# A change to a kernel

A Trainium2 kernel in raw Bass. Each change is traced through the code before it is run; then its result is given, and at the end why.

## The inputs

From the reference program:

~~~python
D_MODEL = 1024
BATCH = 1
SEQ = 256
DEPTH = 1
HEAD_DIM = 64
SWA_HEADS = 4
SWA_KV_HEADS = 2
SWA_WINDOW = 128
SWA_BLOCK = 128
MOBA_HEADS = 4
MOBA_BLOCK = 256
MOBA_TOPK = 3
MOBA_QCHUNK = 64
DN_HEADS = 4
DN_HEAD_DIM = 128
DN_CONV = 4
DN_CHUNK = 64
D_FF = 2816
FFN_CONV = 3
NORM_EPS = 1e-6
NEG_INF = -1e30
SWA_Q = SWA_HEADS * HEAD_DIM
SWA_KV = SWA_KV_HEADS * HEAD_DIM
MOBA_W = MOBA_HEADS * HEAD_DIM
DN_W = DN_HEADS * DN_HEAD_DIM
MIX_WIDTH = SWA_Q + MOBA_W + DN_W
IN_SPLIT_SIZES = (SWA_Q, SWA_KV, SWA_KV, MOBA_W, MOBA_W, MOBA_W, 3 * DN_W, DN_W, DN_HEADS, DN_HEADS)
IN_WIDTH = SWA_Q + 2 * SWA_KV + 3 * MOBA_W + 4 * DN_W + 2 * DN_HEADS
DEPTH_2 = 2
CHUNK = 64
N_A = DEPTH_2 // 2
N_B = DEPTH_2 - N_A
GMLP_BLOCK = 128
GATE_DIM = 2 * D_MODEL
A_GROUPS = 8
A_GROUP_DIM = GATE_DIM // A_GROUPS
B_HEADS = 8
QK_NOPE = 128
QK_ROPE = 64
V_HEAD = 128
Q_LORA = 384
KV_LORA = 256
ROPE_THETA = 10000.0
Q_BLOCK = 128
D_FF_2 = 4 * D_MODEL
EPS = 1e-6
def setup_inputs(seed=0):
    out = dict(first_inputs(seed))
    for name, value in second_inputs(seed + 1).items():
        if name != "x":
            out[name + "_2"] = value
    return out
def setup_inputs(seed=0):
    import zlib
    import numpy as np
    out = dict(_drawn_inputs(seed))
    spreads = {}
    factors = {'ffn_conv_b': 3.253,
     'a_ln_v_g_2': 7.473,
     'a_ln_v_b_2': 8.0,
     'b_q_norm_g_2': 8.0,
     'kv_src_norm_g_2': 7.498,
     'kv_a_norm_g_2': 6.149}
    for name, (base, spread) in spreads.items():
        noise = np.random.default_rng([zlib.crc32(name.encode()), seed]).standard_normal(out[name].shape)
        drawn = base * np.exp(spread * noise) if base else spread * noise
        out[name] = __import__('jax').numpy.asarray(drawn.astype(out[name].dtype))
    for name, factor in factors.items():
        out[name] = (out[name] * factor).astype(out[name].dtype)
    return out
~~~

## The kernel

This version passes the check below. Parts that the changes do not touch are left out, as marked.

~~~python
import math
from contextlib import ExitStack
import concourse.bass as bass
from concourse import mybir
ALU = mybir.AluOpType
ACT = mybir.ActivationFunctionType
F32 = mybir.dt.float32
F32R = mybir.dt.float32r
I32 = mybir.dt.int32
AX_X = mybir.AxisListType.X
P = 128
S = 256
# ... lines 13 to 25 left out
NH = 4
DN = 128
CH = 64
# ... lines 29 to 44 left out
T_ID, T_TRI, T_BLK, T_NEG, T_LEV = 0, 128, 256, 384, 512
# ... lines 46 to 49 left out
def build(nc, I, out, stages):
    ctx = ExitStack()
    with ctx:
# ... lines 53 to 68 left out
        ident = sb("ident", [P, P])
# ... lines 70 to 74 left out
        banks = ctx.enter_context(nc.psum_tensor("ps", [P, 8, 512], F32))
        ps = [banks[:, b, :] for b in range(8)]
        W, ACC = ps[:4], ps[4:]
# ... lines 78 to 233 left out
        def features(o, w, c, act, k, wait=None):
# ... lines 235 to 239 left out
        def tokens(o, w, c, act, k, tb, wait=None):
# ... lines 241 to 260 left out
        def start_act_dmas(act):
            act.dma_start(ident[:], I["table"][:, T_ID:T_ID + P]).then_inc(id_in, 16)
# ... lines 263 to 280 left out
        def start_pe(pe):
            pe.wait_ge(par_in, 16 * 10)
            pe.wait_ge(par_ok, 1)
            pe.transpose(W[3][:, 0:109], pstage[0:109, 0, :], ident[0:109, 0:109])
            pe.transpose(W[3][:, 109:197], pstage[0:88, 1, :], ident[0:88, 0:88])
            pe.transpose(W[3][:, 197:285], pstage[0:88, 2, :], ident[0:88, 0:88]).then_inc(par_tr, 1)
        def gain_pe(pe):
            pe.wait_ge(id_in, 16)
            pe.wait_ge(g_in, 16)
            pe.transpose(W[3][:, 0:KT], pstage[0:KT, 0, :], ident[0:KT, 0:KT]).then_inc(par_tr, 1)
        def gain_act(act):
            act.wait_ge(par_tr, 1)
            nc.scalar.copy(par[:, 0:KT], W[3][:, 0:KT]).then_inc(par_ok, 1)
        def start_act(act):
            act.wait_ge(par_tr, 2)
            nc.scalar.copy(par[:, KT:NPAR], W[3][:, KT:NPAR]).then_inc(par_ok, 1)
            act.wait_ge(par_ok, 2)
        def warm(pe, n, x=ident[:]):
# ... lines 299 to 387 left out
        def norm_hi(act, n, gain, tiles=range(KT)):
# ... lines 389 to 392 left out
            for t in tiles:
# ... lines 394 to 397 left out
                if gain is None:
                    nc.scalar.copy(hT_hi[:, t, :], turned(n, t)).then_inc(n_hi, 1)
# ... lines 400 to 434 left out
        def turn_pe(pe, n, h, tb):
            pe.wait_ge(x_done, 4 * (n - 1) + (2 * tb + h if n in AFTER_POST else 2 * h + tb) + 1)
            for t in range(4 * h, 4 * h + 4):
# ... lines 438 to 441 left out
                mm = pe.transpose(turned(n, t)[:, tb * P:(tb + 1) * P], X[:, tb, t * P:(t + 1) * P], ident[:])
                if tb:
                    mm.then_inc(n_tr, 1)
        def norm_pe(pe, n, after_post):
# ... lines 446 to 448 left out
            for tb in range(TB):
# ... lines 450 to 452 left out
                for t in (0, 4, 1, 5, 2, 6, 3, 7):
                    if n and tb == 0 and 0 < t < 4 and not after_post:
                        pe.wait_ge(x_done, 4 * (n - 1) + t + 1)
                    mm = pe.transpose(turned(n, t)[:, tb * P:(tb + 1) * P], XN[:, tb, t * P:(t + 1) * P], ident[:])
# ... lines 457 to 461 left out
        def block_turn(pe, n, h, tb):
            pe.wait_ge(x_done, 4 * (n - 1) + 2 * tb + h + 1)
            for i in range(8 * h + 4 * tb, 8 * h + 4 * tb + 4):
# ... lines 465 to 469 left out
                pe.transpose(block_at(i), X[:, tb, t * P:(t + 1) * P], ident[:]).then_inc(n_tr, 1)
# ... lines 471 to 570 left out
        def up(o, u, wait=None):
# ... lines 572 to 610 left out
        def row_pe(bank, col):
            for tb in range(TB):
                mm = nc.tensor.matmul(bank[:, tb * P:(tb + 1) * P], col[:, tb:tb + 1].to_broadcast([P, P]), ident[:],
# ... lines 614 to 693 left out
        def plain_act(act, f, per, func, n, extra=None):
            def step(j, m, u, i):
# ... lines 696 to 702 left out
                nc.scalar.copy(act_hi[:, m, :], act_f[:, m, :]).then_inc(f.hi, 1)
# ... lines 704 to 768 left out
        def mlp_act(act, f, n, extra=None):
            def step(j, m, u, i):
# ... lines 771 to 776 left out
                else:
                    act.wait_ge(f.f, f.base + j)
                    nc.scalar.copy(tiles2(act_tmp, m % 3), banks[:, b:b + 2, S:2 * S]).then_inc(f.t, 1)
# ... lines 780 to 782 left out
                nc.scalar.copy(act_hi[:, m % 3, :], act_f[:, m % 3, :]).then_inc(f.hi, 1)
# ... lines 784 to 866 left out
        def ffn_act(act, f):
            def step(j, m, u, i):
                first = isinstance(j, int) and j == 0
                for half in range(2):
                    if not first:
                        act.wait_ge(unit_used, u + half + 1 + i * PERIOD)
                        act.wait_ge(f.f, j)
                        nc.scalar.copy(tiles2(act_tmp, 2 * m + half), banks[:, 2 * half:2 * half + 2, S:2 * S]).then_inc(f.e, 1)
# ... lines 875 to 883 left out
                nc.scalar.copy(act_hi[:, m, :], act_f[:, m, :]).then_inc(f.hi, 1)
                if not first:
                    split_hi(act, u + 5, i)
            def ending(j, m, u):
# ... lines 888 to 901 left out
                for t in range(PAIR):
                    c = slice(t * S, (t + 1) * S)
                    act.wait_ge(f.f, j + 1 + t)
                    nc.scalar.copy(act_hi[:, m, c], g[:, c]).then_inc(f.hi, 1)
            act.wait_ge(par_ok, 2)
            act.wait_ge(row_ps, 1)
            nc.scalar.copy(rrow, ACC[3][:, 0:S]).then_inc(row_sb, 1)
# ... lines 909 to 911 left out
        def ffn_dve(dve, f):
            def step(j, m, u, i):
                first = isinstance(j, int) and j == 0
                for half in range(2):
                    bank, y = scaled[:, 2 * m + half, :], act_tmp[:, 2 * m + half, :]
# ... lines 917 to 927 left out
                    for back, done in ((1, f.c1), (2, f.c2)):
                        for t in range(PAIR):
# ... lines 930 to 934 left out
                            nc.vector.scalar_tensor_tensor(ys, bank[:, t * S:(t + 1) * S - back],
                                                           conv_taps(j, half, t, 2 - back), ys, ALU.mult,
                                                           ALU.add).then_inc(done, 1)
# ... lines 938 to 948 left out
            def ending(j, m, u):
# ... lines 950 to 958 left out
                def taps(half, t):
                    dve.wait_ge(f.t, j * 4 + 2 * half + t + 1)
                    for back, done in ((1, f.c1), (2, f.c2)):
# ... lines 962 to 964 left out
                        nc.vector.scalar_tensor_tensor(ys, z[:, half, t * S:(t + 1) * S - back], conv_taps(j, half, t, 2 - back),
                                                       ys, ALU.mult, ALU.add).then_inc(done, 1)
# ... lines 967 to 1058 left out
        def spatial_pe(pe):
            pe.wait_ge(s_in, 48)
            pe.wait_ge(r_t, 2)
            for g in range(4, GG):
                pe.transpose(ACC[g // 2 - 2][:, S + g % 2 * P:S + (g % 2 + 1) * P], wsr[:, g, :], ident[:])
            pe.wait_ge(r_t, 3)
            for g in range(4):
                tr = pe.transpose(ACC[2][:, g * P:(g + 1) * P], wsr[:, g, :], ident[:])
            tr.then_inc(s_wt, 1)
        def spatial_rows_pe(pe):
            pe.wait_ge(r_t, 4)
            pe.transpose(ACC[3][:, S:S + 2 * GT], lnr[0:2 * GT, :], ident[0:2 * GT, 0:2 * GT])
        def spatial_act(act):
            nc.scalar.copy(lnp, ACC[3][:, S:S + 2 * GT]).then_inc(s_ws, 1)
        def spatial_dve(dve):
# ... lines 1074 to 1079 left out
            nc.vector.memset(wsT[CH:P, :, 0:CH], 0.0).then_inc(s_wz, 1)
# ... lines 1081 to 1155 left out
        def gmlp_act(act, n, f):
            u0 = first_unit["gmlp"]
            act.wait_ge(n_rstd, TB * n + TB)
            for q in range(4):
                split_hi(act, u0 + 2 * q + 3)
                if q == 3:
                    act.wait_ge(row_ps, 2)
                    nc.scalar.copy(rrow, ACC[0][:, 0:S]).then_inc(row_sb, 1)
# ... lines 1164 to 1257 left out
        def at_turn(pe, gr):
# ... lines 1259 to 1261 left out
            for kb in range(gr.tb + 1):
                for h in range(NH):
                    tr = pe.transpose(turn_bank(gr, kb)[:, h * P:(h + 1) * P], pr[:, h, kb * P:(kb + 1) * P], ident[:])
                tr.then_inc(a_t, 1)
        def at_out(pe, gr):
            pe.wait_ge(a_pt, gr.nb0 + gr.tb + 1)
            if gr.g >= 2:
                pe.wait_ge(a_ol, gr.g - 1)
            for h in range(NH):
                o = gr.where["psum"](out_bank(gr), h)
                for kb in range(gr.tb + 1):
                    mm = nc.tensor.matmul(o, gr.v(h, kb), PT[:, kb, h, :], start=kb == 0, stop=kb == gr.tb)
            mm.then_inc(a_o, 1)
        def at_max(dve, gr, behind_scores=None):
# ... lines 1276 to 1278 left out
            for b in range(2):
                hs = gr.heads[b]
                dve.wait_ge(a_s, gr.ns0 + b + 1)
                bank = gr.banks[0][b][:, 0:2 * gr.n].rearrange("p (h k) -> p h k", k=gr.n)
                nc.vector.scalar_tensor_tensor(pr[:, hs, :], bank, gr.scale, gr.bias(hs), ALU.mult,
# ... lines 1284 to 1315 left out
        def at_copy(act, gr):
            if gr.g >= 1:
                act.wait_ge(a_o, gr.g)
            for kb in range(gr.tb + 1):
                act.wait_ge(a_t, gr.nb0 + kb + 1)
                nc.scalar.copy(PT[:, kb, :, :], turn_bank(gr, kb)[:].rearrange("p (h q) -> p h q", h=NH)).then_inc(a_pt, 1)
        def at_hi(act, gr):
            act.wait_ge(a_o, gr.g + 1)
            dst, src = gr.where["out"](hT_hi, out_bank(gr))
            nc.scalar.copy(dst, src).then_inc(a_oh, 1)
# ... lines 1326 to 1330 left out
        def at_keep(act, gr, x):
            act.wait_ge(a_o, gr.g + 1)
            dst, src = gr.where["out"](x, out_bank(gr))
            nc.scalar.copy(dst, src).then_inc(a_ol, 1)
# ... lines 1335 to 1360 left out
        Q_BANKS = ((W[2], W[3]), (ACC[0], ACC[1]), (ACC[2], W[0]), (ACC[3], W[2]))
# ... lines 1362 to 1365 left out
        def mla_groups():
            out = []
            for hg in range(2):
                for tb in range(TB):
# ... lines 1370 to 1381 left out
                    where = {"psum": lambda bank, h: bank[:, h * P:(h + 1) * P],
                             "out": lambda x, bank, tb=tb, hg=hg: (x[:, hg * NH:(hg + 1) * NH, tb * P:(tb + 1) * P],
                                                                   bank[:].rearrange("p (h q) -> p h q", h=NH))}
# ... lines 1385 to 1401 left out
        def sums_pe(bank, sq, k):
            for tb in range(TB):
                for t in range(k):
                    mm = nc.tensor.matmul(bank[:, tb * 8:(tb + 1) * 8], sq[:, t, tb * P:(tb + 1) * P], onec[:],
# ... lines 1406 to 1430 left out
        def mla_pe(pe, n, gs):
# ... lines 1432 to 1479 left out
            at_out(pe, gs[0])
# ... lines 1481 to 1487 left out
            at_out(pe, gs[1])
# ... lines 1489 to 1497 left out
            at_out(pe, gs[2])
            at_turn(pe, gs[3])
            down_tb(u0 + 10, acts[1], 1, True)
            at_out(pe, gs[3])
# ... lines 1502 to 1508 left out
        def mla_act(act, n, gs):
# ... lines 1510 to 1521 left out
            nc.scalar.copy(rkv, W[3][:, 0:S]).then_inc(row_sb, 1)
# ... lines 1523 to 1530 left out
            def queries(g):
                act.wait_ge(unit_used, u0 + (5, 6, 8, 9)[g])
                nc.scalar.copy(qnT[:, 2 * g:2 * g + 2, :], Q_BANKS[g][0][:].rearrange("p (h s) -> p h s", h=2)).then_inc(m_qn, 1)
# ... lines 1534 to 1536 left out
            nc.scalar.copy(kpe[0:ROPE, 0, :], W[1][0:ROPE, 0:S])
            nc.scalar.copy(kpe[ROPE:P, 1, :], W[1][ROPE:P, 0:S])
# ... lines 1539 to 1569 left out
        def angles_dve(dve, j):
            sgn, inv = mtab[:, S + 1:S + 2], mtab[:, S:S + 1]
            def left(r, k, quarter):
                return [lambda: nc.vector.scalar_tensor_tensor(r, k, -C1, ang, ALU.mult, ALU.add),
                        lambda: nc.vector.scalar_tensor_tensor(r, k, -C2, r, ALU.mult, ALU.add),
                        lambda: nc.vector.scalar_tensor_tensor(r, k, -C3, r, ALU.mult, ALU.add),
                        lambda: nc.vector.tensor_scalar(r, r, quarter, 3.1415925, ALU.add, ALU.min),
# ... lines 1577 to 1601 left out
        def mla_dve(dve, n, gs):
# ... lines 1603 to 1606 left out
            def rope_crossed(g):
                bank, b = Q_BANKS[g][1], ropet[:, 2 * (g % 2) + 1, :]
# ... lines 1609 to 1611 left out
                for c in range(0, P, ROPE // 2):
                    src, to = slice(c, c + ROPE // 2), slice(c ^ ROPE // 2, (c ^ ROPE // 2) + ROPE // 2)
                    nc.vector.tensor_tensor(b[to], bank[src, 0:S], sinT[src], ALU.mult).then_inc(m_rp, 1)
            def rope_sum(g):
                bank = Q_BANKS[g][1]
                a, b = ropet[:, 2 * (g % 2), :], ropet[:, 2 * (g % 2) + 1, :]
                nc.vector.tensor_tensor(a, bank[:, 0:S], cosT, ALU.mult).then_inc(m_rp, 1)
# ... lines 1619 to 1626 left out
            def latent_lo(dst, bank, t, gain, done):
                dve.wait_ge(m_chi, done)
                nc.vector.scalar_tensor_tensor(dst[1][:, t, :], bank, par[:, gain + t:gain + t + 1],
# ... lines 1630 to 1666 left out
            rope_sum(2)
            rope(3)
            split_lo(dve, u0 + 9)
            at_lo(dve, gs[0])
            at_max(dve, gs[2])
            at_lo(dve, gs[1])
            at_recip(dve, gs[2])
            at_max(dve, gs[3])
            split_lo(dve, u0 + 10)
            at_recip(dve, gs[3])
            split_lo(dve, u0 + 11)
            at_lo(dve, gs[2])
            split_lo(dve, u0 + 12)
            at_lo(dve, gs[3])
            split_lo(dve, u0 + 13)
        cut = cutter()
        qaT = cut(2, S)
        kaZ = cut(2, S)
        va = cut(TB, P)
        qbT = cut(2, S)
        kbZ = cut(NH, S)
        vb = cut(TB, S)
        qT, kT, vT = cut(NH, S), cut(NH, S), cut(NH, S)
        zs = cut(TB, NH * DN)
        ktok, vtok, kbg = cut(G8, P), cut(G8, P), cut(G8, P)
        Lm, Em, Dm, Ym = (cut(G8, P) for _ in range(4))
        msk = cut(3 + LEVELS, P)
        oT = cut(4, S)
        St = act_f[:, 2, :].rearrange("p (h e) -> p h e", h=NH)
        kdec = vT.rearrange("p h s -> p (h s)").rearrange("p (g d) -> p g d", g=G8)
        sqT = XN[:, 0, :].rearrange("p (h s) -> p h s", s=S)
        un, wTm, orow, At = Dm, Lm, Lm, Ym
        EM = rows[:].rearrange("p (g e) -> p g e", g=G8)
        osq = kbg
        eG = act_tmp[:, 1, :].rearrange("p (h e) -> p h e", h=NH)
        alibi = XN[:].rearrange("p a b -> p (a b)").rearrange("p (k h s) -> p k h s", k=2, h=NH)
        dd = sb("dd", [P, 260])
        dnr = sb("dnr", [P, DN])
        at_dd = [0]
        def small(*shape):
            n = math.prod(shape)
            v = dd[:, at_dd[0]:at_dd[0] + n]
            at_dd[0] += n
            return v.rearrange("p (a b) -> p a b", a=shape[0]) if len(shape) > 1 else v
        sinkb, alog, dtb = small(NH), small(NH), small(NH)
        ba = small(TB, 8)
        tt, ab, e1, e2, l2, be1, beta, spl, graw = (small(TB, NH) for _ in range(9))
        ea = small(NH)
        gcl = small(2, G8)
        eg, egd, egl, bg = (small(G8) for _ in range(4))
        ss, sse, ri = small(G8), small(G8), small(G8)
        oss, ose, ori, qeps = small(G8), small(G8), small(G8), small(G8)
        e_p, d_t, d_c, d_si, a_split = (sem(f"d_{x}") for x in ("ep", "t", "c", "si", "as"))
        d_in, d_al = sem("d_in"), sem("d_al")
        d_ab, d_ex, d_gm, d_gc, d_es, d_ch = (sem(f"d_{x}") for x in ("ab", "ex", "gm", "gc", "es", "ch"))
        d_kr, d_sq, d_ss, d_ri, d_kt, d_t2, d_kn = (sem(f"d_{x}") for x in ("kr", "sq", "ss", "ri", "kt", "t2", "kn"))
        d_kd, d_di, d_ed, d_kk, d_la = (sem(f"d_{x}") for x in ("kd", "di", "ed", "kk", "la"))
        v_o, v_y, v_m, v_e, v_u, v_d, v_dc = (sem(f"v_{x}") for x in ("o", "y", "m", "e", "u", "d", "dc"))
        d_vr, d_vt, d_qk, d_qa, d_qd, d_at, d_ac = (sem(f"d_{x}") for x in ("vr", "vt", "qk", "qa", "qd", "at", "ac"))
        u_p, u_c = sem("u_p"), sem("u_c")
        c_w, c_v, c_k, c_s, c_o = (sem(f"c_{x}") for x in ("w", "v", "k", "s", "o"))
        f_sq, f_ss, f_se, f_ri, f_o, f_tr, f_hi, f_lo, f_zd = (sem(f"f_{x}") for x in ("sq", "ss", "se", "ri", "o", "tr", "hi", "lo", "zd"))
        def four(bank):
            return bank[:].rearrange("p (h e) -> p h e", h=NH)
        def per_head(x, tb, n=P):
            return x[:, tb * NH:(tb + 1) * NH].unsqueeze(2).to_broadcast([P, NH, n])
        def gs_(tb):
            return slice(tb * NH, (tb + 1) * NH)
        def heads(tb):
            return [(h, tb * NH + h, slice(h * P, (h + 1) * P)) for h in range(NH)]
        def level_mask(lv):
            if lv == 0:
                return msk[:, 3, :].unsqueeze(1).to_broadcast([P, NH, P])
            return msk[:, 3 + lv, 0:CH].unsqueeze(1).to_broadcast([P, NH, CH])
        dm = Dm.rearrange("p g e -> p (g e)")
        Dc = dm[:, 0:512].rearrange("p (t e) -> p t e", t=NH)
        Ec = dm[:, 512:1024].rearrange("p (g e) -> p g e", g=G8)
        Yc = Ym[:, 0:4, :].rearrange("p g e -> p (g e)").rearrange("p (c t e) -> p c t e", c=2, t=NH)
        HALF = (slice(0, CH), slice(CH, P))
        TILES = [(t, c, j) for t in range(NH) for c, j in ((0, 0), (1, 1), (0, 1), (1, 0))]
        def quarter(bank):
            return bank[:, 0:NH * CH].rearrange("p (t e) -> p t e", t=NH)
        def mix_groups():
            out = []
            for kind in (1, 0):
                for tb in range(TB):
                    def q(h, tb=tb, kind=kind):
                        t = h // 2 if kind else h % 2
                        return [(qbT if kind else qaT)[:, t, tb * P:(tb + 1) * P]]
                    def k(h, tb=tb, kind=kind):
                        return [(kbZ[:, h, 0:(tb + 1) * P] if kind else kaZ[:, h // 2, 0:(tb + 1) * P])]
                    def v(h, kb, kind=kind):
                        return vb[:, kb, h * HD:(h + 1) * HD] if kind else va[:, kb, h // 2 * HD:(h // 2 + 1) * HD]
                    def bias(hs, tb=tb, kind=kind):
                        return alibi[:, kind, hs, (1 - tb) * P:S]
                    where = {"psum": lambda bank, h: bank[h % 2 * HD:(h % 2 + 1) * HD, h // 2 * P:(h // 2 + 1) * P],
                             "out": lambda x, bank, tb=tb, kind=kind: (x[:, 2 * kind:2 * kind + 2, tb * P:(tb + 1) * P],
                                                                       bank[:, 0:S].rearrange("p (t q) -> p t q", t=2))}
                    gr = add_group(Group(tb, q, k, v, HD ** -0.5, bias, None if kind else sinkb, where, 1))
                    gr.banks = ((ps[6], ps[7]), (ps[6], ps[7]), ps[7])
                    gr.heads = (slice(0, NH, 2), slice(1, NH, 2)) if kind else (slice(0, 2), slice(2, 4))
                    out.append(gr)
            return out
        LAST = LEVELS
        QB, K0, K1, ZB, KB, VB, KAVA, QA, V0, V1, Q0, Q1, Z1, O0 = range(14)
        CONVS = ((K0, ps[1], kT, 0, 4), (K1, ps[0], kT, 2, 6), (V0, ps[1], vT, 0, 8), (V1, ps[0], vT, 2, 10),
                 (Q0, ps[1], qT, 0, 0), (Q1, ps[0], qT, 2, 2))
        KEYS = (ps[4], ps[5])
        YE = (ps[2], ps[3])
        DT = (ps[4], ps[5])
        def mix_pool(pool, n):
            start_norm_pool(pool)
            pool.wait_ge(landed[ZB % RAW], landed_at[ZB])
            pool.dma_start(msk, I["table"][:, T_TRI:T_MLA].rearrange("p (a b) -> p a b", b=P)).then_inc(d_in, 16)
            pool.dma_start(sinkb, I["swa_sinks"][0].partition_broadcast(P)).then_inc(d_in, 16)
            pool.dma_start(alog, I["dn_a_log"][0].partition_broadcast(P)).then_inc(d_in, 16)
            pool.dma_start(dtb, I["dn_dt_bias"][0].partition_broadcast(P)).then_inc(d_in, 16)
            pool.dma_start(dnr[:], I["dn_norm"][0].partition_broadcast(P)).then_inc(d_in, 16)
            pool.wait_ge(landed[VB % RAW], landed_at[VB])
            pool.wait_ge(n_tr, n_tr_count[n] + 4)
            pool.dma_start(alibi, I["alibi"].rearrange("p (k h s) -> p k h s", k=2, h=NH)).then_inc(d_al, 16)
            pool.wait_ge(d_ss, 2)
            nc.gpsimd.tensor_scalar(sse, ss, EPS, None, ALU.add).then_inc(d_ri, 1)
            pool.wait_ge(d_ri, 1)
            nc.gpsimd.tensor_tensor(ri, sse, mhalf[:, 0:G8], ALU.pow).then_inc(d_ri, 1)
            spatial_loads(pool, mix_gs)
            pool.wait_ge(d_qa, 2)
            rows_load(pool, 0, post_rows["mix"])
            for tb in range(TB):
                pool.wait_ge(f_se, tb + 1)
                nc.gpsimd.tensor_tensor(ori[:, gs_(tb)], ose[:, gs_(tb)], mhalf[:, 0:NH], ALU.pow).then_inc(f_ri, 1)
        def mix_pe(pe, n, ready, gs):
            u0 = first_unit["mix"]
            def unit_in(k):
                pe.wait_ge(lo_ready, u0 + k + 1)
            def feature_half(k, bank, t):
                if t == 0:
                    unit_in(k)
                mm = features(bank[:, t * S:(t + 1) * S], weights(u0 + k, KT), slice(t * P, (t + 1) * P), HT, KT)
                if t:
                    mm.then_inc(unit_used, 1)
            def token_half(k, bank, tb):
                if tb == 0:
                    unit_in(k)
                mm = tokens(bank[:, tb * UC:(tb + 1) * UC], weights(u0 + k, KT), slice(0, UC), HT, KT, tb)
                if tb:
                    mm.then_inc(unit_used, 1)
            def rows_out(bank, x, tb, done):
                for h in range(NH):
                    tr = pe.transpose(bank[:, h * P:(h + 1) * P], x[:, h, tb * P:(tb + 1) * P], ident[:])
                tr.then_inc(done, 1)
            def turn(bank, x, tb, done):
                for h, g, hs in heads(tb):
                    tr = pe.transpose(bank[:, hs], x[:, g, :], ident[:])
                tr.then_inc(done, 1)
            def products(bank, a, b, tb, done):
                for h, g, hs in heads(tb):
                    mm = nc.tensor.matmul(bank[:, hs], a[:, g, :], b[:, g, :], start=True, stop=True)
                mm.then_inc(done, 1)
            up_by_tile(pe, ps[0], u0 + QB, ready)
            start_pe(pe)
            up_by_tile(pe, ps[1], u0 + K0, None)
            unit_in(K1)
            pe.wait_ge(e_p, 1)
            up(ps[0], u0 + K1)
            unit_in(ZB)
            pe.wait_ge(par_ok, 2)
            for tb in range(TB):
                mm = tokens(ps[2 + tb][:, 0:UC + 8], weights(u0 + ZB, KT), slice(0, UC + 8), HT, KT, tb)
            mm.then_inc(unit_used, 1)
            pe.wait_ge(d_si, 2)
            for tb in range(TB):
                rows_out(KEYS[tb], kT, tb, d_kr)
            unit_in(KB)
            pe.wait_ge(d_c, 6)
            up(ps[1], u0 + KB)
            pe.wait_ge(d_c, 12)
            token_half(VB, ps[0], 0)
            pe.wait_ge(e_p, 2)
            pe.wait_ge(d_in, 80)
            pe.wait_ge(d_ab, 2)
            gr = graw.rearrange("p a b -> p (a b)")
            nc.tensor.matmul(ps[2][:, 0:G8], msk[:, 0, :], gr, start=True, stop=True)
            nc.tensor.matmul(ps[2][:, G8:2 * G8], msk[:, 1, :], gr, start=True, stop=True).then_inc(d_gm, 1)
            token_half(VB, ps[0], 1)
            for tb in range(TB):
                if tb:
                    pe.wait_ge(d_gc, 1)
                for h, g, hs in heads(tb):
                    mm = nc.tensor.matmul(ps[3 - tb][:, hs], gr[:, g:g + 1].to_broadcast([P, P]), msk[:, 0, :], start=True, stop=True)
                mm.then_inc(d_gm, 1)
            for tb in range(TB):
                pe.wait_ge(d_kt, tb + 1)
                turn(KEYS[tb], ktok, tb, d_t2)
            pe.wait_ge(e_p, 3)
            at_scores(pe, gs[0])
            unit_in(KAVA)
            features(ps[1][:, 0:S], weights(u0 + KAVA, KT), slice(0, P), HT, KT)
            for tb in range(TB):
                mm = tokens(ps[1][:, S + tb * P:S + (tb + 1) * P], weights(u0 + KAVA, KT), slice(P, 2 * P), HT, KT, tb)
            mm.then_inc(unit_used, 1)
            for tb in range(TB):
                pe.wait_ge(d_kn, tb + 1)
                for h, g, hs in heads(tb):
                    kn = kT[:, h, tb * P:(tb + 1) * P]
                    mm = nc.tensor.matmul(KEYS[tb][:, hs], kn, kn, start=True, stop=True)
                mm.then_inc(d_kk, 1)
            at_turn(pe, gs[0])
            unit_in(QA)
            pe.wait_ge(e_p, 4)
            up(ps[0], u0 + QA)
            at_out(pe, gs[0])
            def level_first(tb):
                pe.wait_ge(v_o, tb + 1)
                if tb == 0:
                    pe.wait_ge(d_es, 1)
# ... lines 1883 to 1891 stand in the diff
                    mm = nc.tensor.matmul(YE[c][HALF[j], t * CH:(t + 1) * CH], Lm[HALF[c], 2 * t + j, HALF[c]], Ec[HALF[c], 2 * t + j, :],
                                          start=True, stop=True)
                    if t == NH - 1 and (c, j) in ((0, 1), (1, 0)):
                        mm.then_inc(v_y, 1)
            def level_back(lv):
                pe.wait_ge(v_m, 2 * lv)
                pe.wait_ge(v_dc, lv)
                for t, j, c in TILES:
                    mm = nc.tensor.matmul(YE[j][HALF[c], t * CH:(t + 1) * CH], Dc[HALF[j], t, HALF[c]], Yc[HALF[j], c, t, :],
                                          start=True, stop=True)
# ... lines 1902 to 1907 stand in the diff
                        mm = nc.tensor.matmul(YE[1][HALF[j], t * CH:(t + 1) * CH], Lm[HALF[1], 2 * t + j, HALF[0]],
                                              Ec[HALF[1], 2 * t + j, :], start=True, stop=True)
                mm.then_inc(v_y, 1)
            def last_back():
                pe.wait_ge(v_m, 2 * LAST - 1)
                pe.wait_ge(v_dc, LAST)
                for t in range(NH):
                    for j in range(2):
                        mm = nc.tensor.matmul(YE[j][HALF[0], t * CH:(t + 1) * CH], Dc[HALF[j], t, HALF[0]], Yc[HALF[j], 0, t, :],
                                              start=True, stop=True)
                        if t == NH - 1:
                            mm.then_inc(v_e, 1)
            def values_out(tb):
                pe.wait_ge(d_si, 3)
                if tb:
                    pe.wait_ge(d_vt, tb)
                rows_out(DT[1], vT, tb, d_vr)
            for tb in range(TB):
                level_first(tb)
            pe.wait_ge(e_p, 5)
            feature_half(V0, ps[1], 0)
            level_front(1)
            pe.wait_ge(e_p, 6)
            pe.wait_ge(a_ol, gs[0].g + 1)
            at_scores(pe, gs[1])
            feature_half(V0, ps[1], 1)
            level_back(1)
            feature_half(V1, ps[0], 0)
            level_front(2)
            feature_half(V1, ps[0], 1)
            level_back(2)
            at_turn(pe, gs[1])
            pe.wait_ge(d_c, 18)
            feature_half(Q0, ps[1], 0)
            level_front(3)
            at_out(pe, gs[1])
            feature_half(Q0, ps[1], 1)
# ... lines 1945 to 1960 stand in the diff
            last_front()
            pe.wait_ge(d_c, 30)
            token_half(Z1, ps[1], 0)
            last_back()
            token_half(Z1, ps[1], 1)
            def query_keys(tb):
                pe.wait_ge(d_si, 4)
                if tb:
                    pe.wait_ge(u_c, 3)
                for h, g, hs in heads(tb):
                    mm = nc.tensor.matmul(DT[tb][:, hs], qT[:, h, tb * P:(tb + 1) * P], kT[:, h, tb * P:(tb + 1) * P],
                                          start=True, stop=True)
                mm.then_inc(d_qk, 1)
            def query_sums(tb):
                for h, g, hs in heads(tb):
                    mm = nc.tensor.matmul(ps[6][:, 8 * g:8 * g + 8], sqT[:, h, tb * P:(tb + 1) * P], onec[:], start=True, stop=True)
                return mm
            pe.wait_ge(v_u, 2 * LAST + 2)
            pe.wait_ge(v_dc, LAST + 1)
            for tb in range(TB):
                pe.wait_ge(d_vt, tb + 1)
                products(YE[tb], Em, vtok, tb, u_p)
            pe.wait_ge(d_kt, TB + 1)
            products(DT[1], kbg, Em, 1, u_p)
            at_turn(pe, gs[3])
            query_keys(0)
            def state_in():
                products(ps[2], kdec, un, 0, c_k)
            def state_w():
                for h, g, hs in heads(1):
                    mm = nc.tensor.matmul(ps[3][:, hs], wTm[:, g, :], St[:, h, :], start=True, stop=True)
                mm.then_inc(c_w, 1)
            def state_out():
                for h, g, hs in heads(1):
                    nc.tensor.matmul(ps[1][:, hs], qT[:, h, P:S], St[:, h, :], start=h == 0, stop=False, skip_group_check=True)
            def inside(tb):
                pe.wait_ge(d_ac, tb + 1)
                for h, g, hs in heads(tb):
                    mm = nc.tensor.matmul(ps[tb][:, hs], At[:, g, :], un[:, g, :], start=tb == 0 and h == 0, stop=True,
                                          skip_group_check=True)
                mm.then_inc(c_o, 1)
            def out_part(k, r, t, tb, h, first=False, last=False):
                w = weights(u0 + k, PAIR)
                return mm3(ACC[2 * tb + h][:], [x[:, 2 * r + t, tb * P:(tb + 1) * P] for x in HT],
                           [x[:, t, h * 512:(h + 1) * 512] for x in w], first, last)
            def pieces_of(k, r, first):
                return [(k, r, t, tb, h, first and t == 0) for t in range(PAIR) for tb in range(TB) for h in range(2)]
            early = pieces_of(O0, 1, True)
            def early_parts(count):
                for x in early[:count]:
                    mm = out_part(*x)
                del early[:count]
                if not early:
                    mm.then_inc(unit_used, 1)
            pe.wait_ge(u_c, 1)
            pe.wait_ge(d_kd, 1)
            state_in()
            at_out(pe, gs[3])
            pe.wait_ge(d_qa, 1)
            turn(DT[0], At, 0, d_at)
            query_keys(1)
            pe.wait_ge(d_si, 5)
            query_sums(0)
            query_sums(1).then_inc(d_qk, 1)
            pe.wait_ge(c_s, 1)
            state_w()
            pe.wait_ge(d_qa, 2)
            turn(DT[1], At, 1, d_at)
            pe.wait_ge(d_qd, 1)
            pe.wait_ge(e_p, 7)
            state_out()
            pe.wait_ge(d_c, 36)
            inside(0)
            pe.wait_ge(lo_ready, u0 + O0 + 1)
            pe.wait_ge(a_split, 2)
            pe.wait_ge(d_ac, 2)
            pe.wait_ge(d_qa, 3)
            pe.wait_ge(a_ol, gs[3].g + 1)
            early_parts(2)
            pe.wait_ge(c_v, 1)
            inside(1)
            early_parts(6)
            pe.wait_ge(f_o, 2)
            turn(ps[2], orow, 0, f_tr)
            pe.wait_ge(lo_ready, u0 + O0 + 2)
            late = pieces_of(O0 + 1, 0, False)
            for x in late:
                mm = out_part(*x)
            mm.then_inc(unit_used, 1)
            pe.wait_ge(f_o, 4)
            turn(ps[3], orow, 1, f_tr)
            pe.wait_ge(lo_ready, u0 + O0 + 3)
            for tb in range(TB):
                pe.wait_ge(f_lo, tb + 1)
                for t in range(PAIR):
                    for h in range(2):
                        mm = out_part(O0 + 2, 2, t, tb, h)
                if tb:
                    mm.then_inc(unit_used, 1)
                else:
                    pe.wait_ge(lo_ready, u0 + O0 + 4)
                for h in range(2):
                    for t in range(PAIR):
                        mm = out_part(O0 + 3, 3, t, tb, h, last=t == PAIR - 1)
                    mm.then_inc(unit_used if h and tb else acc_done, 1)
        def at_recip(dve, gr):
            m = a_mx[:, gr.g % 2, :]
            dve.wait_ge(a_e, gr.ne0 + NH + (gr.sink is not None))
            if gr.sink is not None:
                nc.vector.tensor_tensor(m[:, 16:20], m[:, 8:12], m[:, 12:16], ALU.add).then_inc(a_sd, 1)
                dve.wait_ge(a_sd, gr.g - 1)
                nc.vector.reciprocal(m[:, 20:24], m[:, 16:20]).then_inc(a_rd, 1)
            else:
                nc.vector.reciprocal(m[:, 20:24], m[:, 8:12]).then_inc(a_rd, 1)
        def at_scale(act, gr):
            pr, m = probs(gr), a_mx[:, gr.g % 2, :]
            act.wait_ge(a_rd, gr.g + 1)
            for h in range(NH):
                mul = nc.scalar.mul(pr[:, h, :], pr[:, h, :], m[:, 20 + h:21 + h])
            mul.then_inc(a_p, 1)
        def mix_act(act, n, gs):
            u0 = first_unit["mix"]
            def first_taps(m, split=True):
                k, bank, x, t0, c0 = CONVS[m]
                act.wait_ge(unit_used, u0 + k + 1)
                for t in range(PAIR):
                    c = CONV_D + 3 * 12 + c0 + t
                    nc.scalar.mul(x[:, t0 + t, :], bank[:, t * S:(t + 1) * S], par[:, c:c + 1]).then_inc(d_t, 1)
                if split:
                    split_hi(act, u0 + k + 3)
            def silu(x, m):
# ... lines 2092 to 2099 stand in the diff
                last.then_inc(v_dc, 1)
            act.wait_ge(unit_used, u0 + QB + 1)
            nc.scalar.copy(qbT, ps[0][:].rearrange("p (t s) -> p t s", t=2)).then_inc(e_p, 1)
            start_act(act)
            nc.scalar.activation(stat[:, 15:16], stat[:, 0:1], ACT.Silu)
            first_taps(0, False)
            split_hi(act, u0 + QB + 3)
            split_hi(act, u0 + K0 + 3)
            first_taps(1, False)
            silu(kT[:, 0:2, :], 0)
            silu(kT[:, 2:4, :], 1)
            split_hi(act, u0 + K1 + 3)
            act.wait_ge(unit_used, u0 + ZB + 1)
            for tb in range(TB):
                nc.scalar.copy(ba[:, tb, :], ps[2 + tb][:, UC:UC + 8])
            for tb in range(TB):
                z = nc.scalar.copy(zs[:, tb, 0:UC], ps[2 + tb][:, 0:UC])
            z.then_inc(e_p, 1)
            for tb in range(TB):
                act.wait_ge(d_kr, tb + 1)
                nc.scalar.activation(Lm[:, gs_(tb), :], four(KEYS[tb]), ACT.Square).then_inc(d_sq, 1)
            split_hi(act, u0 + ZB + 3)
            act.wait_ge(d_ab, 1)
            act.wait_ge(d_in, 80)
            nc.scalar.activation(e1, ba[:, :, 0:NH], ACT.Exp, scale=-1.0).then_inc(d_ex, 1)
            nc.scalar.activation(e2, ab, ACT.Exp, scale=-1.0).then_inc(d_ex, 1)
            nc.scalar.activation(ea, alog, ACT.Exp).then_inc(d_ex, 1)
            act.wait_ge(d_ex, 2)
            nc.scalar.activation(l2, e2, ACT.Ln, bias=1.0).then_inc(d_ex, 1)
            act.wait_ge(unit_used, u0 + KB + 1)
            kz = kbZ.rearrange("p (t e) s -> p t e s", e=2)
            for e in range(2):
                hs = slice(e * HD, (e + 1) * HD)
                last = nc.scalar.copy(kz[hs, :, e, :], ps[1][hs, :].rearrange("p (t s) -> p t s", t=2))
            last.then_inc(e_p, 1)
            split_hi(act, u0 + KB + 3)
            act.wait_ge(d_gm, 1)
            nc.scalar.copy(gcl.rearrange("p a b -> p (a b)"), ps[2][:, 0:16]).then_inc(d_gc, 1)
            act.wait_ge(d_gc, 1)
            nc.scalar.activation(eg, gcl[:, 0, :], ACT.Exp).then_inc(d_gc, 1)
            act.wait_ge(d_ab, 3)
            nc.scalar.activation(egl, egd, ACT.Exp).then_inc(d_gc, 1)
            act.wait_ge(unit_used, u0 + VB + 1)
            nc.scalar.copy(vb, ps[0][:].rearrange("p (b c) -> p b c", b=TB)).then_inc(e_p, 1)
            for tb in range(TB):
                act.wait_ge(d_t2, tb + 1)
                nc.scalar.copy(kT[:, :, tb * P:(tb + 1) * P], four(KEYS[tb])).then_inc(d_kn, 1)
            for tb in range(TB):
                act.wait_ge(d_di, NH * (tb + 1))
                nc.scalar.activation(EM[:, gs_(tb), :], EM[:, gs_(tb), :], ACT.Exp, scale=-1.0).then_inc(d_ed, 1)
            split_hi(act, u0 + VB + 3)
            at_exp(act, gs[0])
            act.wait_ge(d_gm, 3)
            nc.scalar.activation(eG, four(ps[2]), ACT.Exp).then_inc(d_es, 1)
            at_scale(act, gs[0])
            act.wait_ge(unit_used, u0 + KAVA + 1)
            nc.scalar.copy(kaZ[0:HD, 0, :], ps[1][0:HD, 0:S])
            nc.scalar.copy(kaZ[HD:P, 1, :], ps[1][HD:P, 0:S])
            nc.scalar.copy(va, ps[1][:, S:2 * S].rearrange("p (b c) -> p b c", b=TB)).then_inc(e_p, 1)
            split_hi(act, u0 + KAVA + 3)
            at_copy(act, gs[0])
            act.wait_ge(unit_used, u0 + QA + 1)
            nc.scalar.copy(qaT, ps[0][:].rearrange("p (t s) -> p t s", t=2)).then_inc(e_p, 1)
            split_hi(act, u0 + QA + 3)
            at_keep(act, gs[0], oT)
            def new_rows(tb):
                act.wait_ge(u_p, tb + 1)
                nc.scalar.copy(un[:, gs_(tb), :], four(YE[tb])).then_inc(u_c, 1)
            lower_copies(0)
            first_taps(2)
            at_exp(act, gs[1])
            lower_copies(1)
            at_scale(act, gs[1])
            first_taps(3, False)
            at_copy(act, gs[1])
            split_hi(act, u0 + V1 + 3)
            lower_copies(2)
            at_keep(act, gs[1], oT)
            silu(vT, 3)
# ... lines 2179 to 2197 left out
            nc.scalar.copy(wTm[:, gs_(1), :], four(DT[1])).then_inc(u_c, 1)
# ... lines 2199 to 2201 left out
            nc.scalar.copy(zs[:, :, UC:2 * UC], ps[1][:].rearrange("p (b c) -> p b c", b=TB)).then_inc(e_p, 1)
            at_keep(act, gs[3], oT)
            act.wait_ge(d_at, 1)
            nc.scalar.copy(At[:, gs_(0), :], four(DT[0])).then_inc(d_ac, 1)
            act.wait_ge(a_ol, gs[3].g + 1)
            nc.scalar.copy(hT_hi[:, 0:4, :], oT).then_inc(a_split, 1)
            act.wait_ge(d_at, 2)
            nc.scalar.copy(At[:, gs_(1), :], four(DT[1])).then_inc(d_ac, 1)
            act.wait_ge(e_p, 7)
            nc.scalar.activation(zs, zs, ACT.Silu).then_inc(d_si, 1)
            for tb in range(TB):
                act.wait_ge(c_o, tb + 1)
                nc.scalar.activation(osq[:, gs_(tb), :], four(ps[tb]), ACT.Square).then_inc(f_sq, 1)
            split_hi(act, u0 + Z1 + 3)
            for tb in range(TB):
                act.wait_ge(f_tr, tb + 1)
                nc.scalar.copy(hT_hi[:, 4:8, tb * P:(tb + 1) * P], four(ps[2 + tb])).then_inc(f_hi, 1)
                split_hi(act, u0 + O0 + 3 + tb)
        def mix_dve(dve, n, gs):
            u0 = first_unit["mix"]
            nc.vector.memset(Em[HALF[1], :, HALF[0]], 0.0)
# ... lines 2223 to 2229 left out
            def other_taps(m):
                k, bank, x, t0, c0 = CONVS[m]
                dve.wait_ge(d_t, 2 * m + 2)
                for back in (1, 2, 3):
                    for t in range(PAIR):
# ... lines 2235 to 2238 left out
                        nc.vector.scalar_tensor_tensor(ys, bank[:, t * S:(t + 1) * S - back], par[:, c:c + 1], ys,
                                                       ALU.mult, ALU.add).then_inc(d_c, 1)
            def masked(lv):
                for c in range(2):
                    dve.wait_ge(v_y, 2 * lv + c + 1)
                    nc.vector.tensor_tensor(Yc[:, c, :, :], quarter(YE[c]), level_mask(lv), ALU.mult).then_inc(v_m, 1)
            def upper(lv):
                for j in range(2):
                    e = Ec.rearrange("p (t j) e -> p t j e", j=2)[:, :, j, :]
                    dve.wait_ge(v_e, 2 * (lv - 1) + j + 1)
                    nc.vector.tensor_tensor(e, e, quarter(YE[j]), ALU.subtract).then_inc(v_u, 1)
            def last_masked():
                dve.wait_ge(v_y, 2 * LAST + 1)
                nc.vector.tensor_copy(Yc[:, 0, :, :], quarter(YE[1])).then_inc(v_m, 1)
            def last_upper():
                for j in range(2):
                    dve.wait_ge(v_e, 2 * (LAST - 1) + j + 1)
                    nc.vector.tensor_scalar(Em[HALF[0], j::2, HALF[1]], quarter(YE[j])[HALF[0]], -1.0, None, ALU.mult).then_inc(v_u, 1)
# ... lines 2257 to 2276 left out
            for tb in range(TB):
                nc.vector.tensor_tensor(ktok[:, gs_(tb), :], four(KEYS[tb]), per_head(ri, tb), ALU.mult).then_inc(d_kt, 1)
# ... lines 2279 to 2305 left out
            for tb in range(TB):
                dve.wait_ge(v_y, tb + 1)
                for c in range(2):
                    idb = ident[HALF[c], HALF[c]].unsqueeze(1).to_broadcast([CH, NH, CH])
                    unit_less = nc.vector.tensor_tensor(Ec[HALF[c], gs_(tb), :], idb, four(YE[tb])[HALF[c], :, HALF[c]], ALU.subtract)
                unit_less.then_inc(v_u, 1)
            split_lo(dve, u0 + QA + 3)
            def values(tb):
                dve.wait_ge(d_vr, tb + 1)
                nc.vector.tensor_tensor(vtok[:, gs_(tb), :], four(DT[1]), per_head(be, tb), ALU.mult).then_inc(d_vt, 1)
# ... lines 2316 to 2319 left out
            def queries(tb):
                dve.wait_ge(d_qk, tb + 1)
                for h, g, hs in heads(tb):
                    last = nc.vector.tensor_tensor(At[:, g, :], DT[tb][:, hs], EM[:, g, :], ALU.mult)
# ... lines 2324 to 2358 left out
            def new_values():
                dve.wait_ge(c_w, 1)
                dve.wait_ge(u_c, 2)
                nc.vector.tensor_tensor(un[:, gs_(1), :], un[:, gs_(1), :], four(ps[3]), ALU.subtract).then_inc(c_v, 1)
            def state():
                dve.wait_ge(c_k, 1)
                nc.vector.tensor_copy(St, four(ps[2])).then_inc(c_s, 1)
# ... lines 2366 to 2372 left out
            def rows_dve(tb):
                zt = zs[:, tb, :].rearrange("p (h e) -> p h e", h=NH)
                dve.wait_ge(f_ri, tb + 1)
                nc.vector.tensor_tensor(orow[:, gs_(tb), :], four(ps[tb]), per_head(ori, tb), ALU.mult).then_inc(f_o, 1)
# ... lines 2377 to 2379 left out
            def low_rows(tb):
                dve.wait_ge(f_hi, tb + 1)
                nc.vector.tensor_tensor(hT_lo[:, 4:8, tb * P:(tb + 1) * P], four(ps[2 + tb]),
# ... lines 2383 to 2562 left out
def constants():
# ... lines 2564 to 2571 left out
    for lv in range(LEVELS):
        b = 1 << lv
        r, c = i[:, None] // b, i[None, :] // b
        below = (r % 2 == 1) & (c == r - 1)
        within = below[0:CH, 0:CH].T
        t[:, T_LEV + lv * P:T_LEV + (lv + 1) * P] = np.tile(within, (2, 2)) if lv else below
    q, k = i[:, None], np.arange(S)[None, :] - P
    t[:, T_MLA:T_MLA + S] = np.where(k // CH <= q // CH, 0.0, -1e30)
# ... lines 2580 to 2611 left out
~~~

## The check

Each version is built for the chip and then run in the instruction-level simulator with its race detector on. The run must end, and the outputs must be finite and agree with the reference within bounds. A version can fail by a data race, a semaphore race, a deadlock, NaN or inf, wrong values, a read of memory that it has not written, or a refusal by the build. The simulator fills memory that was never written with NaN and refuses most reads of bytes that still belong to an earlier tile. The race detector takes semaphore waits and drains, with what follows from them, as order. Queue order serves between TensorE's matmuls and transposes, except in the row-tile case below; on another engine it does not order a compute instruction's write after an earlier compute instruction's read, whatever the distance. It also counts as data races, when nothing orders them, two engines on one PSUM bank and 32-partition quadrant, reads included; two matmuls from different row tiles of one tiling mode into one bank and quadrant; and two Pool instructions in which different Q7 cores both read or both write the same 16 partitions, the cores being counted from each operand's start partition. A wait on an engine's compute instruction covers its earlier compute instructions. Most reads of SBUF or PSUM bytes last written under another tensor's name are refused, padding included.

## Change 1, to the kernel above

~~~diff
--- before.py
+++ after.py
@@ -1883,9 +1883,11 @@
                 turn(YE[tb], Ym, tb, v_y)
             def turn_compact(lv):
                 pe.wait_ge(v_u, 2 * lv)
-                for t in range(NH):
-                    tr = pe.transpose(DT[0][:, t * P:(t + 1) * P], Ec[:, 2 * t:2 * t + 2, :].rearrange("p g e -> p (g e)"), ident[:])
-                tr.then_inc(v_d, 1)
+                for t, c, j in TILES:
+                    mm = nc.tensor.matmul(DT[c][HALF[j], t * CH:(t + 1) * CH], Ec[HALF[c], 2 * t + j, :], ident[HALF[c], HALF[c]],
+                                          start=True, stop=True)
+                    if t == NH - 1 and (c, j) in ((0, 1), (1, 0)):
+                        mm.then_inc(v_d, 1)
             def level_front(lv):
                 turn_compact(lv)
                 for t, c, j in TILES:
@@ -1902,6 +1904,7 @@
                     if t == NH - 1 and (c, j) in ((0, 1), (1, 0)):
                         mm.then_inc(v_e, 1)
             def last_front():
+                pe.wait_ge(d_vt, 2)
                 turn_compact(LAST)
                 for t in range(NH):
                     for j in range(2):
@@ -1945,16 +1948,19 @@
             level_back(3)
             pe.wait_ge(a_ol, gs[1].g + 1)
             at_scores(pe, gs[2])
-            values_out(0)
             level_front(4)
             pe.wait_ge(d_c, 24)
             feature_half(Q1, ps[0], 0)
+            pe.wait_ge(v_dc, 4)
+            values_out(0)
             level_back(4)
             feature_half(Q1, ps[0], 1)
             at_turn(pe, gs[2])
+            pe.wait_ge(d_vt, 1)
             level_front(5)
+            at_out(pe, gs[2])
+            pe.wait_ge(v_dc, 5)
             values_out(1)
-            at_out(pe, gs[2])
             level_back(5)
             pe.wait_ge(a_ol, gs[2].g + 1)
             at_scores(pe, gs[3])
@@ -2092,8 +2098,10 @@
                 act.wait_ge(d_c, 6 * m + 6)
                 nc.scalar.activation(x, x, ACT.Silu).then_inc(d_si, 1)
             def lower_copies(lv):
-                act.wait_ge(v_d, lv + 1)
-                nc.scalar.copy(Dc, four(DT[0])).then_inc(v_dc, 1)
+                for c in range(2):
+                    act.wait_ge(v_d, 2 * lv + c + 1)
+                    done = nc.scalar.copy(Dc[:, :, HALF[c]], quarter(DT[c]))
+                done.then_inc(v_dc, 1)
             def whole_copies():
                 for c in range(2):
                     last = nc.scalar.copy(Em[HALF[c], :, HALF[c]], Ec[HALF[c], :, :])
~~~

### Trace

1. The hunks in order.
- `turn_compact`: four 128x128 transposes into DT[0] (ps[4]) become sixteen 64x64 matmuls by `ident` into DT[0] and DT[1] (ps[4], ps[5]). `v_d` rises by 2 per level instead of 1.
- `last_front`: gains `pe.wait_ge(d_vt, 2)` before the turn.
- PE schedule: `values_out(0)` moves from before `level_front(4)` to after the first Q1 half, behind `v_dc` 4. `d_vt` 1 is awaited before `level_front(5)`. `at_out(pe, gs[2])` moves ahead of `values_out(1)`, which gains a wait on `v_dc` 5.
- `lower_copies`: one copy of ps[4] becomes two copies, from ps[4] and ps[5], into Dc[:, :, HALF[c]], with waits on `v_d` 2lv+c+1 and one `v_dc` increment at the end.

2. Values. The old transpose gave DT[0][64j+e, 128t+p] = Ec[p, 2t+j, e], copied straight into Dc[64j+e, t, p]. The new matmul has stationary Ec[HALF[c], 2t+j, :], which is [64, 64], and moving `ident[HALF[c], HALF[c]]`, the diagonal 64x64 block. The output at partition 64j+e, column 64t+r is therefore Ec[64c+r, 2t+j, e]. `quarter(DT[c])` is bank[:, 0:256] seen as [128, 4, 64], and it lands in Dc[:, t, 64c+r]. For t=3, c=1, j=0, columns 192:256 of ps[5], partitions 0:64, go to Dc[0:64, 3, 64:128], which is the same element as before. Shapes match at [128, 4, 64]. The products are fp32 values times 1 plus zeros, with no accumulation across matmuls.

3. Operand legality. Both operands start at partition 0 or 64 together, the output starts at 0 or 64, and everything is fp32. `ident` is written whole by its DMA. Ec is filled for both halves and both tb by the `unit_less` loop before `v_u` reaches 2, so no NaN enters a zero product at level 1. Each output lies in one bank.

4. Could two row tiles meet in one bank? The row tile is c (input partitions), and the bank is DT[c]. Row tile 0 writes only ps[4] and row tile 1 only ps[5]; j chooses the quadrants. Each matmul has start=True and nothing in the bank is accumulating, so clearing bits harms nothing. `level_front` and `level_back` use ps[2] and ps[3].

5. Does `v_d` rise at the right matmuls? TILES for t=3 runs (0,0), (1,1), (0,1), (1,0). The increment on (0,1) is the last write to ps[4]; the one on (1,0) is the last write to ps[5]. Level 1 gives 1 and 2, and `lower_copies(0)` waits for 1, then 2. Middle: `turn_compact(4)` gives 7 and 8, and `lower_copies(3)` waits for 7 and 8. For the last, `v_y` is 2 from the first turns plus 10 from levels 1 to 5, then 13 = 2*LAST+1, so LAST is 6. `turn_compact(6)` gives 11 and 12, as `lower_copies(5)` would ask. When ACT reads ps[4] after the first increment, the only PE write left in the turn is to ps[5]. No bank is shared at that moment.

6. Is Dc overwritten while `level_back` still reads it? `lower_copies(lv)` waits on a matmul of `turn_compact(lv+1)`, which stands after `level_back(lv)` on PE. A wait on that increment covers the earlier matmuls. `level_back(lv)` waits for `v_dc` lv, put on the second copy, which covers the first.

7. First use of ps[5] by the turn. Before level 1, KEYS[1] holds the key products. `turn_compact(1)` waits for `v_u` 2, put on a DVE instruction after both `v_y` waits; `v_y` 2 follows PE's `v_o` 2. The DVE line that reads the key products in KEYS[1] is left out, but the Ym it leads to is what `level_first(1)` turns, so reads on DVE ahead of it are covered. ACT's copy from KEYS[1] was awaited through `d_kn` 2.

8. Reuse between levels. `turn_compact(lv)` overwrites both banks after `level_back(lv-1)` waited for `v_dc` lv-1, which is past both copies of the preceding turn. For lv=2, `v_dc` 1 is `lower_copies(0)`. The order holds in both banks.

9. `values_out(0)` writes ps[5]. `level_front(4)` wrote it, ACT reads it in `lower_copies(3)`, and the new `pe.wait_ge(v_dc, 4)` precedes the transposes. DVE then reads ps[5] in `values(0)` after `d_vr` 1. ACT cannot be in that bank, since its next read needs `turn_compact(5)`. That turn is held by `pe.wait_ge(d_vt, 1)`, which is the end of DVE's read. Closed.

10. `values_out(1)` writes ps[5] after `turn_compact(5)`. `v_dc` 5 ends `lower_copies(4)`, and `d_vt` 1 is inside the helper. `values(1)` reads it and raises `d_vt` 2, for which `last_front` waits before writing ps[5]. Later, `products(DT[1], kbg, Em, 1, u_p)` comes after `v_dc` LAST+1, beyond `lower_copies(5)`. `query_keys(1)` still waits for `u_c` 3.

11. Do the new waits close a cycle? On ACT, `silu(vT, 3)` is printed after `lower_copies(2)`; it needs convolution taps from earlier PE halves, not `values_out`. `v_dc` 4 and 5 were awaited already by `level_back(4)` and `level_back(5)`. `at_out(gs[2])` now runs before the `v_dc` 5 wait, so an ACT `at_keep` of that group placed before `lower_copies(4)` would not block.

12. DVE's order decides the rest. `level_front(4)` now precedes `values_out(0)`, so DVE must not wait in `values(0)` before `upper(3)`. `level_front(5)` needs `values(0)` to come before `masked(5)`. `last_front` needs `values(1)` before `last_masked`. These calls are in left-out lines and are not altered. An order such as masked(4), values(0), upper(4), masked(5), values(1), upper(5) satisfies all three. The printed lines show no cycle.

13. Moved reads of vT. `kdec` is a view of vT, and `values_out(1)` reads vT later than before by one `at_out`. The write of `kdec` is left out; a wait on `d_vr` 2 through `values(1)`, or on any later PE increment such as `v_e` of level 5, still covers it. `at_out(gs[2])` writes its own bank ps[7] and keeps its `a_pt` and `a_ol` waits; the following `at_scores(gs[3])` still waits for `a_ol`.

14. Weighing. Values, counts, row tiles and bank hand-overs all close. The riskiest new access is the turn's write to ps[5], shared with the value rows; it is closed by `pe.wait_ge(v_dc, 4)`, `pe.wait_ge(d_vt, 1)`, `pe.wait_ge(v_dc, 5)` and `pe.wait_ge(d_vt, 2)`. What stays open is a deadlock through the unseen DVE order. The forecast is a pass.

Verdict before the run: it passes the check (chance of passing: 82 in 100).

### Result

The version passed the check.

## Why change 1 passed

A near version failed with a data race:

~~~text
PsumBankConflict: PSUM bank conflict (core 0): Activation READ(ps) and the earlier PE WRITE(ps) both use PSUM bank 2, partitions 0-31, and nothing orders them: the earlier instruction is PE instruction #556 and engine Activation is only synchronized with PE instructions through #542.
Prior Instruction I-4305 :  PE Matmult out=[dt.float32@ps_set+1216:[[4096, 64], [1, 64]]] in=[dt.float32@union_set+13440:[[17300, 64], [1, 64]], dt.float32@union_set+11264:[[17300, 64], [1, 64]]] start_tensor_calc=True stop_tensor_calc=True tile_size=(64, 64) tile_position=(0, 0) 
[cut]
~~~

From that version to this one:

~~~diff
--- before.py
+++ after.py
@@ -1747,6 +1747,4 @@
         def quarter(bank):
             return bank[:, 0:NH * CH].rearrange("p (t e) -> p t e", t=NH)
-        def turned_half(bank):
-            return bank[:, NH * CH:2 * NH * CH].rearrange("p (t e) -> p t e", t=NH)
         def mix_groups():
             out = []
@@ -1887,8 +1885,8 @@
                 pe.wait_ge(v_u, 2 * lv)
                 for t, c, j in TILES:
-                    tr = nc.tensor.matmul(turned_half(YE[c])[HALF[j], t, :], Ec[HALF[c], 2 * t + j, :], ident[HALF[c], HALF[c]],
+                    mm = nc.tensor.matmul(DT[c][HALF[j], t * CH:(t + 1) * CH], Ec[HALF[c], 2 * t + j, :], ident[HALF[c], HALF[c]],
                                           start=True, stop=True)
                     if t == NH - 1 and (c, j) in ((0, 1), (1, 0)):
-                        tr.then_inc(v_d, 1)
+                        mm.then_inc(v_d, 1)
             def level_front(lv):
                 turn_compact(lv)
@@ -1907,4 +1905,5 @@
                         mm.then_inc(v_e, 1)
             def last_front():
+                pe.wait_ge(d_vt, 2)
                 turn_compact(LAST)
                 for t in range(NH):
@@ -1950,14 +1949,17 @@
             pe.wait_ge(a_ol, gs[1].g + 1)
             at_scores(pe, gs[2])
-            values_out(0)
             level_front(4)
             pe.wait_ge(d_c, 24)
             feature_half(Q1, ps[0], 0)
+            pe.wait_ge(v_dc, 4)
+            values_out(0)
             level_back(4)
             feature_half(Q1, ps[0], 1)
             at_turn(pe, gs[2])
+            pe.wait_ge(d_vt, 1)
             level_front(5)
+            at_out(pe, gs[2])
+            pe.wait_ge(v_dc, 5)
             values_out(1)
-            at_out(pe, gs[2])
             level_back(5)
             pe.wait_ge(a_ol, gs[2].g + 1)
@@ -2099,5 +2101,5 @@
                 for c in range(2):
                     act.wait_ge(v_d, 2 * lv + c + 1)
-                    done = nc.scalar.copy(Dc[:, :, HALF[c]], turned_half(YE[c]))
+                    done = nc.scalar.copy(Dc[:, :, HALF[c]], quarter(DT[c]))
                 done.then_inc(v_dc, 1)
             def whole_copies():
~~~

The easiest place to break is ACT copying a turned half while PE runs on. `lower_copies` starts on `v_d` 2*lv+c+1, but `level_front` issues its products right after the turn, with no wait for `v_dc`. The check's rule decides it: two engines on one PSUM bank and quadrant need an order, even at disjoint columns; the PSUM page gives the same hazard.

The near version turned into columns 256:512 of YE[c], banks 2 and 3, which the front also writes. The message's write at ps+1216 is bank 2, column 192, from partition 0, with both inputs in `union_set`. That fits the front's t=3, c=0, j=0 product, likely the pair's PE side. ACT was ordered through #542; the turn's (0, 1) matmul is 14 matmuls before that product, and 556 - 542 = 14.

Here the turn writes `DT[c][HALF[j], t * CH:(t + 1) * CH]` and ACT reads `quarter(DT[c])`, banks 4 and 5, while the front stays in 2 and 3. Bank 5 is shared with the value rows. `pe.wait_ge(v_dc, 4)` and `pe.wait_ge(v_dc, 5)` follow ACT's reads; `pe.wait_ge(d_vt, 1)` and `pe.wait_ge(d_vt, 2)` follow DVE's. `level_back(lv)` awaits `v_dc` before the next turn.

On a chip. No chip run of this version is shown, and a pass in the simulator leaves that open.

The trace in hindsight. The forecast was right. Steps 4, 5, 9 and 10 decided it: fronts in ps[2] and ps[3], turns in ps[4] and ps[5], and four waits around the value rows. Step 5 spoke only of the turn's remaining write; step 4's bank split covers the front that follows, though the trace never joined the two as the main risk. Step 7 (DVE reads of KEYS[1]), step 11 (place of `at_keep`), step 12 (DVE call order) and step 13 (`kdec` writer) rested on left-out lines; the pass settles for the simulator that no deadlock or reported race arises there.

To carry over. When one PSUM turn is split so a copy can start on its first half, check every later TensorE write into the same bank and quadrant up to the next wait on that copy, disjoint columns included; when it moves to a bank with another user, check the waits both ways.
